# A change to a kernel

A Trainium2 kernel in raw Bass. Each change is traced through the code before it is run; then its result is given, and at the end why.

## The inputs

From the reference program:

~~~python
D_MODEL = 1024
BATCH = 1
SEQ = 256
DEPTH = 2
GRID_W = 64
CTX_LEN = 256
HEAD_DIM = 64
MIX_WIDTH = D_MODEL
FOURIER_GROUPS = 4
FOURIER_WIDTH = MIX_WIDTH // 4
FOURIER_GROUP_DIM = FOURIER_WIDTH // FOURIER_GROUPS
GQA_HEADS = (MIX_WIDTH // 2) // HEAD_DIM
GQA_KV_HEADS = GQA_HEADS // 4
NA_HEADS = (MIX_WIDTH // 4) // HEAD_DIM
NA_WIN_H = 8
NA_WIN_W = 16
Q_BLOCK = 128
ROPE_THETA = 10000.0
ROPE_PAIRS_PER_AXIS = HEAD_DIM // 4
D_FF = 256 * math.ceil(8 * D_MODEL / 3 / 256)
N_BRANCHES = 3
N_MOD = 9
EPS = 1e-6
GQA_Q_WIDTH = GQA_HEADS * HEAD_DIM
GQA_KV_WIDTH = GQA_KV_HEADS * HEAD_DIM
NA_WIDTH = NA_HEADS * HEAD_DIM
PROJ_SPLITS = tuple(int(v) for v in np.cumsum([FOURIER_WIDTH, GQA_Q_WIDTH, GQA_KV_WIDTH, GQA_KV_WIDTH, NA_WIDTH, NA_WIDTH, NA_WIDTH]))
IN_PROJ_WIDTH = PROJ_SPLITS[-1] + N_BRANCHES * D_MODEL
kernel_name = "hybrid_gated_mixer_dit_block"
_drawn_inputs = setup_inputs
def setup_inputs(seed: int = 0) -> dict:
    key = jax.random.key(seed)
    ks = jax.random.split(key, 24)
    f32 = jnp.float32
    L, D = DEPTH, D_MODEL
    def w(k, shape, fan_in, gain=1.0):
        return (gain * fan_in ** -0.5) * jax.random.normal(k, shape, f32)
    def g(k, shape):
        return 1.0 + 0.02 * jax.random.normal(k, shape, f32)
    return {
        "x": jax.random.normal(ks[0], (BATCH, SEQ, D), f32),
        "c": jax.random.normal(ks[1], (BATCH, D), f32),
        "ctx": jax.random.normal(ks[2], (BATCH, CTX_LEN, D), f32),
        "c_ctx": jax.random.normal(ks[3], (D,), f32),
        "mod_w": w(ks[4], (L, D, N_MOD * D), D, 0.5),
        "mod_b": 0.01 * jax.random.normal(ks[5], (L, N_MOD * D), f32),
        "norm_ffn1": g(ks[6], (L, D)),
        "ffn1_w_in": w(ks[7], (L, D, 2 * D_FF), D),
        "ffn1_w_out": w(ks[8], (L, D_FF, D), D_FF),
        "norm_mix": g(ks[9], (L, D)),
        "w_in": w(ks[10], (L, D, IN_PROJ_WIDTH), D),
        "q_norm": g(ks[11], (L, HEAD_DIM)),
        "k_norm": g(ks[12], (L, HEAD_DIM)),
        "na_rpb": 0.1 * jax.random.normal(ks[13], (L, NA_HEADS, 2 * NA_WIN_H - 1, 2 * NA_WIN_W - 1), f32),
        "w_fourier": w(ks[14], (L, FOURIER_WIDTH, D), FOURIER_WIDTH),
        "w_gqa_out": w(ks[15], (L, GQA_Q_WIDTH, D), GQA_Q_WIDTH),
        "w_na_out": w(ks[16], (L, NA_WIDTH, D), NA_WIDTH),
        "w_o": w(ks[17], (L, D, D), D),
        "norm_ffn2": g(ks[18], (L, D)),
        "ffn2_w_in": w(ks[19], (L, D, 2 * D_FF), D),
        "ffn2_w_out": w(ks[20], (L, D_FF, D), D_FF),
        "final_norm": g(ks[21], (D,)),
    }
def setup_inputs(seed=0):
    import zlib
    import numpy as np
    out = dict(_drawn_inputs(seed))
    spreads = {}
    factors = {'mod_b': 5.071,
     'norm_ffn1': 8.0,
     'norm_mix': 8.0,
     'q_norm': 8.0,
     'k_norm': 8.0,
     'na_rpb': 8.0,
     'norm_ffn2': 8.0,
     'final_norm': 2.756}
    for name, (base, spread) in spreads.items():
        noise = np.random.default_rng([zlib.crc32(name.encode()), seed]).standard_normal(out[name].shape)
        drawn = base * np.exp(spread * noise) if base else spread * noise
        out[name] = __import__('jax').numpy.asarray(drawn.astype(out[name].dtype))
    for name, factor in factors.items():
        out[name] = (out[name] * factor).astype(out[name].dtype)
    return out
~~~

## The kernel

This version passes the check below. Parts that the changes do not touch are left out, as marked.

~~~python
from contextlib import ExitStack
import numpy as np
import concourse.bass as bass
from concourse import mybir
F32 = mybir.dt.float32
F32R = mybir.dt.float32r
ALU = mybir.AluOpType
ACT = mybir.ActivationFunctionType
AX_X = mybir.AxisListType.X
P = 128
D = 1024
DC = D // P
SEQ = 256
CTX = 256
TOK = SEQ + CTX
TT = SEQ // P
DEPTH = 2
GRID_W = 64
ROWS = SEQ // GRID_W
HD = 64
KV_HEADS = 2
GQA_CHUNKS = 4
NA_HEADS = 4
WIN_H, WIN_W = 8, 16
D_FF = 2816
FH = D_FF // P // 2
FW = 256
FG = 64
N_MOD = 9
MODC = N_MOD * DC
# ... lines 31 to 33 left out
MG = 512
MK = 4
MGC = MG // P
N_START = 4
RING = 4
LO_SPLIT = 4
U_GAP = 16
V_MODB, V_N1, V_NM, V_N2, V_FIN, V_C, V_CC, V_QN, V_KN, V_ROWS = 0, 72, 80, 88, 96, 104, 112, 120, 121, 122
class Phase:
    def __init__(self, plan, steps, kd, w=None):
        self.nu, self.steps, self.kd = len(kd), steps, kd
        self.w = w or [1] * len(kd)
        self.g0 = plan["g"]
# ... lines 47 to 50 left out
    def at(self, j, c, i=0, per=0):
        q = self.nu * c + j
        slot = (self.g0 + q) % RING
        if self.steps == 1:
            same = [self.w[jj] for jj in range(j + 1) if (j - jj) % RING == 0]
            return slot, self.g0 + q, self.base[slot] + 16 * sum(same)
        turns = self.nu * per // RING
        return slot, self.g0 + q + self.nu * per * i, self.base[slot] + 16 * self.w[j] * (q // RING + 1 + turns * i)
def build(nc, t, out):
    ctx = ExitStack()
    sem = {}
    def S(name):
        if name not in sem:
            sem[name] = ctx.enter_context(nc.semaphore(name))
        return sem[name]
    def place(st, name, shape, dt=F32):
        return st.enter_context(nc.sbuf_tensor(name, shape, dt))
# ... lines 68 to 75 left out
    FFN_IN, FFN_OUT = [8, 8], [6, 5]
    phases = {}
# ... lines 78 to 86 left out
    order = list(phases)
# ... lines 88 to 91 left out
    def norm_tokens(k):
        return TOK if k < 5 else SEQ
    BG_PARTS = {(0, 1): {("in", 0): 5, ("out", 0): 4, ("in", 1): 5, ("out", 1): 2}, (0, 2): {("in", 0): 4, ("in", 1): 4},
# ... lines 95 to 101 stand in the diff
        first = N_START * MG + s * WIDE
        parts, at = [], 0
        while at < WIDE:
            l, col = divmod(first + at, N_COLS)
            n = min(WIDE - at, N_COLS - col)
            parts.append((at, l, col, n))
# ... lines 108 to 119 left out
    def between(l):
        nk0, nk1, nq0, nq1, nv0, nv1 = (("head", FILL0 + i) for i in range(6))
        g0, g1, g2 = (("gate", j) for j in range(3))
# ... lines 123 to 136 left out
    u_hi = sb("u_hi", [P, DC, TOK], F32R)
    u_lo = sb("u_lo", [P, DC, TOK], F32R)
# ... lines 139 to 145 left out
    tmp = sb("tmp", [P, 4, TOK])
    mod_part = sb("mod_part", [P, MG])
    ident = sb("ident", [P, P])
# ... lines 149 to 152 left out
    vec = sb("vec", [P, DEPTH, V_ROWS])
    sil = sb("sil", [P, DC, 32])
    modcol = sb("modcol", [P, DEPTH, 2, MODC])
    colA = sb("colA", [P, 6, 2, DC])
    colB = sb("colB", [P, 6, 2, DC])
    colG = sb("colG", [P, 6, 2, DC])
    eps_col = sb("eps_col", [P, 1])
    shift_sum = sb("shift_sum", [P, 2, 2])
# ... lines 161 to 167 left out
    with ExitStack() as st:
# ... lines 169 to 173 left out
        mod_w = place(st, "mod_w", [P, 2, WIDE])
# ... lines 175 to 182 left out
    with ExitStack() as st:
        tok_rows = place(st, "tok_rows", [P, 2 * TT, D])
        mod_first = place(st, "mod_first", [P, N_START, DC, MG])
# ... lines 186 to 188 left out
    with ExitStack() as st:
        cat_hi = place(st, "cat_hi", [P, DC, TOK], F32R)
        cat_lo = place(st, "cat_lo", [P, DC, TOK], F32R)
        with ExitStack() as st2:
# ... lines 193 to 195 left out
            bias = place(st2, "bias", [P, TT, NA_HEADS, SEQ])
# ... lines 197 to 214 left out
    def y_cols(d):
        return tmp[:].rearrange("p a (b n) -> p (a b) n", n=SEQ)[:, d, :].rearrange("p a n -> p (a n)")
    def head_sq(c, n):
# ... lines 218 to 226 stand in the diff
    const_loaded = S("const_loaded")
    def wait(eng, s, value):
# ... lines 229 to 238 stand in the diff
        elif n - lo == 1:
            body(lo)
    def bodies(eng, n, body, mods, peel=False):
# ... lines 242 to 246 left out
    def finished(ph, j, c, i=0, per=0):
        return ph.at(j, c, i, per)[1] + 1
    def ffn_step(l, f, half):
        return ((2 * l + f - 1) * 2 + half) * FH
    def out_step(l, f, half=0):
# ... lines 252 to 257 left out
    def phase_of(k):
        l, w = divmod(k, 3)
        return phases[((l, 1, "in", 0), (l, "head"), (l, 2, "in", 0))[w]]
    def bodies_of_mods(l, f, part, half):
        parts = BG_PARTS.get((l, f), {})
        if (part, half) not in parts:
# ... lines 264 to 272 left out
    def first_bank(k):
        l, w = divmod(k, 3)
        return 0 if w == 1 else 2 * (ffn_step(l, (1, 0, 2)[w], 0) % 2)
# ... lines 276 to 279 left out
    def first_operand(k, v, cols=slice(0, SEQ)):
        if v:
            return u_hi[:, :, SEQ:TOK], u_lo[:, :, SEQ:TOK]
        return tuple(a[:, :, cols] for a in first_x(k))
# ... lines 284 to 289 left out
    def u_lo_of(k):
        return lo_half(norm_tokens(k), u_hi, u_lo)
# ... lines 292 to 297 left out
    def _(sp):
        sp.dma_start(ident[:], t["c_ident"]).then_inc(ident_loaded, 16)
        sp.dma_start(vec_rows[:], t["vec_rows"]).then_inc(vec_loaded, 16)
        for s in range(2):
            rows = (t["x"], t["ctx"])[s]
# ... lines 303 to 314 stand in the diff
                load(phases[order[0]], [(0, P, 0, DC, t["ffn1_w_in"][0].rearrange("(k p) c -> p k c", p=P)[:, :, col:col + P])], j, c, 0, 2)
        load_first(0)
# ... lines 317 to 319 left out
        for G in range(2, N_START):
            load_first(G)
        for key in order:
            ph = phases[key]
            l = key[0]
            if len(key) == 4:
                _, f, part, half = key
                w = t[f"ffn{f}_w_in"][l] if part == "in" else t[f"ffn{f}_w_out"][l]
                w = w.rearrange("(k p) c -> p k c", p=P)
                if part == "in":
                    def body(i, steps=2):
                        for c in range(steps):
                            if ph.g0 == 0 and isinstance(i, int) and i == 0:
                                continue
# ... lines 334 to 340 stand in the diff
                        for c in range(2):
                            for j in range(2):
                                k0, n = half * FH + j * FFN_OUT[0], FFN_OUT[j]
                                load(ph, [(0, P, 0, n, w[:, k0:k0 + n, bass.ds(c * P + i * (2 * P), P)])], j, c, i, 2)
                    turns(sp, DC // 2, body)
            elif key[1] == "head":
                w = t["w_in"][l].rearrange("(k p) c -> p k c", p=P)
                for idx, (kind, col) in enumerate(HEAD):
                    if kind == "q":
                        srcs = [(0, P, 0, DC, w[:, :, COL_Q + HD * h:COL_Q + HD * h + HD]) for h in (col, col + GQA_CHUNKS)]
                        slot, g, _ = ph.at(idx, 0)
                        wait(sp, S("w_lo_ready"), (g - RING + 1) * 2)
                        for up in (0, 1):
                            sp.dma_start(w_raw[:, slot, :, HD * up:HD * up + HD], srcs[up][4]).then_inc(w_loaded[slot], 16)
                    else:
                        load(ph, [(0, P, 0, DC, w[:, :, col:col + P])], idx, 0)
            elif key[1] == "gate":
# ... lines 358 to 361 left out
                def body(i):
                    for j in range(3):
                        load(ph, [(0, P, 0, DC, w[:, :, bass.ds(COL_GATE + j * D + i * P, P)])], j, 0, i, 1)
                    cols = bass.ds(i * P, P)
                    load(ph, [(HD, P, 2, 6, wg[1][:, :, cols]), (0, HD, 2, 6, wg[0][:, :, cols]),
                              (0, P, 0, 2, wf[:, :, cols]), (0, P, 6, 8, wn[:, :, cols])], 3, 0, i, 1)
# ... lines 368 to 370 left out
                def body(i):
                    for c in range(2):
                        for j in range(2):
                            load(ph, [(0, P, 0, DC, w[:, :, bass.ds((2 * c + j) * P + i * (4 * P), P)])], j, c, i, 2)
                turns(sp, 2, body)
        for a in range(TT):
            sp.wait_ge(S("y_rows_act"), a + 1)
            sp.wait_ge(S("y_rows_dve"), a + 1)
            sp.dma_start(out[a * P:a * P + P, :], y_rows[:, a, :]).then_inc(S("stored"), 16)
        sp.wait_ge(S("stored"), 16 * TT)
    @block.gpsimd
    def _(pool):
        for dst, name in ((head_mean, "c_head_mean"), (rope_swap, "c_rope_swap"), (band, "c_band")):
            pool.dma_start(dst[:], t[name]).then_inc(const_loaded, 16)
        pool.memset(ones_mean[:], 1.0 / D).then_inc(S("ones_set"), 1)
# ... lines 386 to 396 stand in the diff
            ph = phases[key]
            l = key[0]
# ... lines 399 to 408 stand in the diff
            elif key[1] == "head":
                for idx in range(len(HEAD)):
                    lo(ph, idx, 0)
            elif key[1] == "gate":
                turns(pool, DC, lambda i: [lo(ph, j, 0, i, 1) for j in range(4)])
# ... lines 414 to 416 left out
    def _(act):
        def hi(ph, j, c, i=0, per=0):
            slot, g, loaded = ph.at(j, c, i, per)
            n = ph.kd[j]
            act.wait_ge(w_loaded[slot], loaded)
            wait(act, S("w_used"), g - RING + 1)
            act.activation(w_hi[:, slot, 0:n, :], w_raw[:, slot, 0:n, :], ACT.Copy).then_inc(S("w_hi_ready"), 1)
# ... lines 424 to 434 left out
        def first_scaled(k, m, i=0):
            act.wait_ge(S("x_done"), x_count(k) + m + 1 + i * 2)
            for v in range(norm_tokens(k) // SEQ):
                cols = slice(SEQ * v, SEQ * v + SEQ)
# ... lines 439 to 442 left out
        def root_of(k):
            n = norm_tokens(k) // P
            act.wait_ge(S("ms_ready"), k)
            act.activation(root[:, 0:n], bank[:, 4, 0:n], ACT.Sqrt, bias=eps_col[:, 0:1]).then_inc(S("root_ready"), 1)
        def norm(k, key=None):
            n = norm_tokens(k)
            if k:
                ph = phases[key]
                root_of(k)
                for q in (3,) if k % 3 == 2 else (2, 3):
                    hi(ph, q % ph.nu, q // ph.nu)
# ... lines 454 to 463 stand in the diff
                        if d < DC - 1:
                            act.wait_ge(S("first_used"), (DC - 1) * (k - 1) + d + 1)
# ... lines 466 to 473 stand in the diff
                act.wait_ge(S("rstd_spread"), k + 1)
                act.activation(rstd[:, 0:n], bank[:, 5, 0:n], ACT.Copy).then_inc(S("rstd_copied"), 1)
                for q in (4, 5) if n == TOK else (5,):
                    hi(ph, q % ph.nu, q // ph.nu)
        def load_mod(G):
            act.wait_ge(S("mod_mm"), 2 * G)
            s, b = wide_of(G)
            for par in range(2):
                for at, l, col, n in wide_parts(s):
                    w = t["mod_w"][l].rearrange("(k p) c -> p k c", p=P)
                    act.dma_start(mod_w[:, par, at:at + n], w[:, 2 * b + par, col:col + n]).then_inc(mod_loaded[par], 16)
        def copy_mod(G):
            act.wait_ge(S("mod_mm"), 2 * G + 2)
            wait(act, S("mod_turned"), G)
            act.activation(mod_part[:], bank[:, 6, :], ACT.Copy).then_inc(S("mod_copied"), 1)
        def ffn(l, f):
# ... lines 490 to 498 left out
            for half in (0, 1):
# ... lines 500 to 512 left out
                def first_silu():
                    act.wait_ge(S("gate_scaled"), 2 * l + f - 1)
                    for v in range(n // SEQ):
                        cols = slice(SEQ * v, SEQ * v + SEQ)
                        last = act.activation(sg[:, s0 % 2, cols], sg[:, s0 % 2, cols], ACT.Silu, bias=shift_sum[:, 1, v:v + 1])
                    last.then_inc(S("silu_ready"), 1)
                def body(i):
                    start = half == 0 and isinstance(i, int) and i == 0
                    for c in range(2):
                        if start and c == 0:
                            if not k:
                                for j in range(2):
                                    hi(ph, j, 2)
                        elif not start:
                            for j in range(2):
                                hi(ph, j, c + 1, i, 2)
                        if c == 1:
                            next_mod(mods, i)
                        if start and c == 0 and k:
                            first_silu()
                        else:
                            silu(c + i * 2, c, i)
# ... lines 535 to 541 left out
                def body(i, tail=False):
                    for c in range(2):
                        if not (tail and c == 1):
                            for j in range(2):
                                hi(ph, j, c + 1, i, 2)
                        if tail and c == 0 and following(key):
                            first_hi(following(key))
                        if c == 1:
                            next_mod(mods, i)
                        if half == 1:
                            square_at(m0 + c + i * 2, DC * (nxt - 1) + c + i * 2, c, c + i * 2, norm_tokens(nxt))
                            if nxt < 6:
                                first_scaled(nxt, c, i)
# ... lines 555 to 560 left out
        for a in range(2 * TT):
            act.wait_ge(rows_loaded[a // TT], 16)
            act.activation(u_lo[:, 2 * a:2 * a + 2, :].rearrange("p a n -> p (a n)"), tok_rows[:, a, :], ACT.Square,
                           accum_out=row_sq[:, a:a + 1]).then_inc(S("row_sq_done"), 1)
        act.wait_ge(S("ones_set"), 3)
        act.wait_ge(S("row_sq_done"), 2 * TT)
# ... lines 567 to 573 stand in the diff
            wait(act, S("o_ready"), job0[l] // 2)
            act.wait_ge(S("mod_mm"), 2 * BG_BASE[l, 1] + 2 * BG_COUNT[l, 1])
            act.dma_start(dft_chan[:], t["c_dft_chan"]).then_inc(S("dft_loaded"), 16)
            act.dma_start(dft_tok[:], t["c_dft_tok"]).then_inc(S("dft_loaded"), 16)
            norm(norm_of(l, 0), (l, "head"))
            ph = phases[l, "head"]
            act.wait_ge(S("u_ready"), DC * (norm_of(l, 0) + 1))
            act.dma_start(rope_cs, t["c_rope"]).then_inc(S("rope_loaded"), 16)
            act.dma_start(bias[:], t["na_bias"][l]).then_inc(S("bias_loaded"), 16)
# ... lines 583 to 626 left out
            def exps(q):
                kind, c, up, s = js[q]
                J = job0[l] + q
# ... lines 630 to 636 left out
            def copy_pt(q):
                J = job0[l] + q
# ... lines 639 to 678 left out
            def body(i, last=False):
                hi(ph, 2, 0, i, 1)
                gate(i, 0)
                hi(ph, 3, 0, i, 1)
                gate(i, 1)
                if not last:
                    hi(ph, 0, 1, i, 1)
                    gate(i, 2)
                    hi(ph, 1, 1, i, 1)
                else:
                    first_hi((l, "wo"))
                    gate(i, 2)
# ... lines 691 to 709 left out
        act.activation(root[:, 0:TT], bank[:, 4, 0:TT], ACT.Sqrt, bias=eps_col[:, 0:1]).then_inc(S("root_ready"), 1)
        act.wait_ge(S("row_rstd"), 1)
        for a in range(TT):
            act.wait_ge(S("yt_first"), a + 1)
            act.activation(y_rows[:, a, 0:512], bank[:, 2 * a, :], ACT.Copy, scale=rstd[:, a:a + 1]).then_inc(S("y_rows_act"), 1)
    @block.vector
    def _(dve):
        chain = [0]
        def link(ins):
# ... lines 719 to 741 stand in the diff
                o = 3 * DC * w + 2 * DC
                link(dve.tensor_tensor(colG[:, k, v, :], modcol[:, l, v, o:o + DC], vec[:, l, o:o + DC], ALU.add))
                if w != 1:
                    link(dve.tensor_scalar(colG[:, k, v, :], colG[:, k, v, :], 0.5, None, ALU.mult))
        def add_squares(Q, par, n):
            dve.wait_ge(S("sq_ready"), Q + 1)
            wait(dve, S("ssq_added"), Q)
            dve.tensor_tensor(ssq[:, 0:n], ssq[:, 0:n], sq[:, par, 0:n], ALU.add).then_inc(S("ssq_added"), 1)
        def first_split(k, m, i=0):
            dve.wait_ge(S("first_hi_done"), DC * (k - 1) + m + 1 + i * 2)
            for v in range(norm_tokens(k) // SEQ):
                xs = x[:, bass.ds(m + i * 2, 1), SEQ * v:SEQ * v + SEQ].rearrange("p a n -> p (a n)")
                hs, ls = (a[:, bass.ds(m + i * 2, 1)].rearrange("p a n -> p (a n)") for a in first_operand(k, v))
                last = dve.scalar_tensor_tensor(out=ls, in0=xs, scalar=colA[:, k, v, bass.ds(m + i * 2, 1)], in1=hs.bitcast(F32),
                                                op0=ALU.mult, op1=ALU.subtract)
            last.then_inc(S("first_u_ready"), 1)
        def rstd_of(k):
            n = norm_tokens(k)
            tiles = n // P
            dve.wait_ge(S("root_ready"), k + 1)
# ... lines 762 to 801 stand in the diff
            dve.tensor_reduce(modcol[:, layer, :, bass.ds(group * MGC, MGC)], parts, AX_X, ALU.add).then_inc(S("mod_kept"), 1)
        def wide_extract(mods, i):
            if not (mods and i in mods and wide_of(mods[i])[1] == DC // 2 - 1):
                return
            G = mods[i]
            dve.wait_ge(S("mod_mm"), 2 * G + 2)
            link(dve.transpose(mod_part[:], bank[:, 6, :]))
            rows = mod_part[:].rearrange("p (a r) -> p r a", r=32)[:, 0:2]
            parts = wide_parts(wide_of(G)[0])
# ... lines 811 to 814 left out
            last.then_inc(S("mod_kept"), 1)
# ... lines 816 to 825 left out
        def update(done, b, m, k, n):
            dve.wait_ge(S("w_used"), done)
            for v in range(n // SEQ):
                cols = slice(SEQ * v, SEQ * v + SEQ)
# ... lines 830 to 833 left out
        def ffn(l, f):
# ... lines 835 to 837 left out
            for half in (0, 1):
# ... lines 839 to 858 left out
                def first_hidden():
                    b = s0 % 2
                    dve.wait_ge(S("w_used"), finished(phases[l, f, "in", 0], 1, 0))
                    for u, (dst, done) in ((1, (sg, "gate_scaled")), (0, (hf, "up_scaled"))):
                        for v in range(n // SEQ):
                            cols = slice(SEQ * v, SEQ * v + SEQ)
# ... lines 865 to 868 left out
                    for v in range(n // SEQ):
                        cols = slice(SEQ * v, SEQ * v + SEQ)
# ... lines 871 to 874 left out
                def body(i):
                    start = half == 0 and isinstance(i, int) and i == 0
                    if start and k:
                        first_hidden()
                    else:
                        hidden(0 + i * 2, 0, i)
                    hidden(1 + i * 2, 1, i)
                    wide_extract(mods, i)
# ... lines 883 to 894 left out
                def body(i):
                    for c in range(2):
# ... lines 897 to 901 left out
                        if half == 1:
# ... lines 903 to 905 left out
                            else:
                                m = c + i * 2
                                dve.wait_ge(S("x_done"), m0 + m + 1)
                                dve.tensor_scalar(y_cols(bass.ds(m, 1)), x[:, bass.ds(m, 1), 0:SEQ].rearrange("p a n -> p (a n)"),
                                                  vec[:, 0, bass.ds(V_FIN + m, 1)], None, ALU.mult).then_inc(S("y_ready_t"), 1)
# ... lines 911 to 917 left out
        dve.tensor_copy(vec[:], vec_bank).then_inc(S("vec_ready"), 1)
        dve.wait_ge(S("vec_ready"), 1)
        link(dve.tensor_scalar(gq[:], vec[:, :, V_QN], HD ** -0.5, None, ALU.mult))
        for d in range(DC):
            if d == DC - 2:
# ... lines 923 to 935 stand in the diff
            norm(k)
            def raw(c):
                idx = QK[c]
                n = head_tokens(l, HEAD[idx][0])
                dve.wait_ge(S("w_used"), finished(phases[l, "head"], idx, 0))
                if c < 2:
                    for v in range(n // SEQ):
                        cols = slice(SEQ * v, SEQ * v + SEQ)
                        last = dve.tensor_tensor(qk[:, c, cols], first_half(k, idx, v), rstd[:, cols], ALU.mult)
                    link(last)
                    for v in range(n // SEQ):
                        cols = slice(SEQ * v, SEQ * v + SEQ)
# ... lines 948 to 964 left out
            def mask_bias(j):
                dve.wait_ge(S("bias_loaded"), 16 * (l + 1))
                part = bias[:, j // 2, 2 * (j % 2):2 * (j % 2) + 2, :].rearrange("p h (i k) -> p (h i) k", k=GRID_W)
# ... lines 968 to 980 left out
            per = 2 if l == DEPTH - 1 else 4
            def maximum(q):
                kind, c, up, s = js[q]
                J = job0[l] + q
# ... lines 985 to 1012 left out
            def normalise(q):
                kind, c, up, s = js[q]
                J = job0[l] + q
# ... lines 1016 to 1022 left out
            def copy_pt(q):
                kind, c, up, s = js[q]
                J = job0[l] + q
# ... lines 1026 to 1054 left out
            def body(i):
                dve.wait_ge(S("sig_ready"), 3 * MG0 + 3 + i * 3)
                dve.wait_ge(S("w_used"), finished(phases[key], 3, 0, i, 1))
                for j in range(3):
                    gates = first_sig(j, n) if isinstance(i, int) and i == 0 else sig[:, j, 0:n]
                    last = dve.tensor_tensor(tmp[:, j, 0:n], bank[:, 3 + j, 0:n], gates, ALU.mult)
                last.then_inc(S("prod_done"), 1)
                dve.wait_ge(S("prod_done"), MG0 + 1 + i)
                dve.tensor_tensor(tmp[:, 3, 0:n], tmp[:, 0, 0:n], tmp[:, 1, 0:n], ALU.add).then_inc(S("sum_step"), 1)
                dve.wait_ge(S("sum_step"), 2 * MG0 + 1 + i * 2)
                dve.tensor_tensor(tmp[:, 3, 0:n], tmp[:, 3, 0:n], tmp[:, 2, 0:n], ALU.add).then_inc(S("sum_step"), 1)
                dve.wait_ge(S("sum_step"), 2 * MG0 + 2 + i * 2)
                ms = mg_hi[:, bass.ds(i, 1), 0:n].rearrange("p a n -> p (a n)")
                dve.tensor_copy(ms, tmp[:, 3, 0:n]).then_inc(S("mg_hi_done"), 1)
                dve.wait_ge(S("mg_hi_done"), MG0 + 1 + i)
                dve.tensor_tensor(mg_lo[:, bass.ds(i, 1), 0:n].rearrange("p a n -> p (a n)"), tmp[:, 3, 0:n],
                                  ms.bitcast(F32), ALU.subtract).then_inc(S("mg_ready"), 1)
# ... lines 1072 to 1091 left out
    def _(pe):
        def products(ph, j, c, i, per, dst, hi_, lo_, k0, n, start, stop, k_wait=None, both_in=None):
            slot, g, _ = ph.at(j, c, i, per)
# ... lines 1095 to 1106 left out
        def three(dst, slot, kk, hi_, lo_, ka, n, start, stop):
            return three_of(dst, slot, kk, hi_[:, ka, 0:n], lo_[:, ka, 0:n], start, stop)
# ... lines 1109 to 1117 left out
        def pair(ph, units, dsts, n, k, first=True):
            early = first and k > 0
            slots, goals = [], []
            for (j, c) in units:
                slot, g, _ = ph.at(j, c)
# ... lines 1123 to 1126 left out
            for kk in range(DC):
# ... lines 1128 to 1133 left out
                for u, (s, d, nn) in enumerate(zip(slots, dsts, n)):
# ... lines 1135 to 1145 left out
                    if kk == DC - 1:
                        last.then_inc(S("w_used"), 1)
                if early:
                    if kk < DC - 1:
                        last.then_inc(S("first_used"), 1)
                    if kk == MEAN_AT[sum(n)]:
                        mean_square(k)
                    if kk == SPREAD_AT[sum(n)]:
# ... lines 1154 to 1183 stand in the diff
                last = pe.matmul(bank[:, 4, a:a + 1], ssq[:, P * a:P * a + P], ones_mean[:, 0:1], start=True, stop=True)
            last.then_inc(S("ms_ready"), 1)
        def spread(k):
            n = norm_tokens(k)
            pe.wait_ge(S("rstd_diag"), k + 1)
# ... lines 1189 to 1196 stand in the diff
                last.then_inc(S("mod_mm"), 1)
        def wide_rounds(G):
            s, b = wide_of(G)
            if b == 0:
                pe.wait_ge(S("mod_copied"), N_START)
                pe.wait_ge(S("mod_kept"), N_START + s)
            for par in range(2):
                pe.wait_ge(mod_loaded[par], wide_loads(G))
# ... lines 1205 to 1209 left out
        def mod_turn(G):
            pe.wait_ge(S("mod_copied"), G + 1)
            wait(pe, S("mod_kept"), G)
            for a in range(MGC):
                last = pe.transpose(bank[:, 7, P * a:P * a + P], mod_part[:, P * a:P * a + P], ident[:])
            last.then_inc(S("mod_turned"), 1)
# ... lines 1216 to 1235 left out
                def body(i):
                    if half == 0 and not k and isinstance(i, int) and i == 0:
                        start_pairs(n)
                        return
                    for c in range(2):
                        hidden(c + i * 2, c, i)
                        if c == 0 and mods and i in mods:
                            wide_rounds(mods[i])
# ... lines 1244 to 1248 left out
                def body(i):
                    for c in range(2):
                        pe.wait_ge(S("x_done"), m0 - 1 + c + i * 2)
                        for j in range(2):
                            def hidden_wait(kc):
                                if kc == 0:
                                    pe.wait_ge(S("h_ready"), s0 + FH - 2)
                                elif kc >= FH - 2:
                                    pe.wait_ge(S("h_ready"), s0 + kc + 1)
                            products(ph, j, c, i, 2, bank[:, 4 + c, 0:n], h_hi, lo_half(n, h_hi, h_lo), j * FFN_OUT[0], n,
                                     j == 0, j == 1, hidden_wait if c == 0 else None,
                                     4 + c if folded_unit(l, f, half, i, c) else None)
                        if c == 0 and mods and i in mods:
                            wide_rounds(mods[i])
# ... lines 1263 to 1271 left out
        def turn_x(d):
            wait(pe, S("x_done"), d - 2)
# ... lines 1274 to 1279 stand in the diff
        for d in range(DC - 2):
            turn_x(d)
        pe.wait_ge(S("sil_ready"), 1)
        mod_rounds(0)
        for d in range(DC - 2, DC):
            turn_x(d)
# ... lines 1286 to 1292 stand in the diff
            pe.wait_ge(S("mod_kept"), mods_done(l, 1))
            ph = phases[l, "head"]
            nh = len(HEAD)
            pe.wait_ge(const_loaded, 16 * 3)
            def statistics(c):
                n = head_tokens(l, HEAD[QK[c]][0])
                pe.wait_ge(S("qk_sq"), 5 * l + c + 1)
                wait(pe, S("qk_root"), 5 * l + c)
                pe.matmul(bank[:, 4, 0:n], head_mean[:], head_sq(c, n), start=True, stop=True).then_inc(S("qk_ms"), 1)
            def swap(c):
                pe.wait_ge(S("qk_normed"), 5 * l + c + 1)
                wait(pe, S("qk_ready"), 5 * l + c)
# ... lines 1305 to 1404 left out
            def transposes(q):
                kind, c, up, s = js[q]
                J = job0[l] + q
# ... lines 1408 to 1460 left out
            def body(i):
                for j in range(3):
                    if isinstance(i, int) and i == 0:
                        continue
                    wait(pe, S("sig_ready"), 3 * MG0 + j - 2 + i * 3)
                    products(ph, j, 0, i, 1, bank[:, j, 0:n], u_hi, u_lo, 0, n, True, True)
                wait(pe, S("prod_done"), MG0 + i)
                if isinstance(i, int):
                    pe.wait_ge(S("cat_ready"), DC * (l + 1))
                slot, g, _ = ph.at(3, 0, i, 1)
                pe.wait_ge(S("w_lo_ready"), g * 2 + 2)
                for b, (k0, k1) in enumerate(((0, 2), (2, 6), (6, 8))):
                    for kk in range(k0, k1):
                        last = three(bank[:, 3 + b, 0:n], slot, kk, cat_hi, cat_lo, kk, n, kk == k0, kk == k1 - 1)
                last.then_inc(S("w_used"), 1)
# ... lines 1476 to 1529 left out
    norm = 1.0 / np.sqrt(SEQ * FG)
    both = np.stack([np.cos(b) * norm, -np.sin(b) * norm])
# ... lines 1532 to 1555 left out
        rows = [a["mod_b"][l], a["norm_ffn1"][l], a["norm_mix"][l], a["norm_ffn2"][l], a["final_norm"], a["c"][0], a["c_ctx"],
                a["q_norm"][l], a["q_norm"][l], a["k_norm"][l], a["k_norm"][l]]
# ... lines 1558 to 1568 left out
~~~

## The check

Each version is built for the chip and then run in the instruction-level simulator with its race detector on. The run must end, and the outputs must be finite and agree with the reference within bounds. A version can fail by a data race, a semaphore race, a deadlock, NaN or inf, wrong values, a read of memory that it has not written, or a refusal by the build. The simulator fills memory that was never written with NaN and refuses most reads of bytes that still belong to an earlier tile. The race detector takes semaphore waits and drains, with what follows from them, as order. Queue order serves between TensorE's matmuls and transposes, except in the row-tile case below; on another engine it does not order a compute instruction's write after an earlier compute instruction's read, whatever the distance. It also counts as data races, when nothing orders them, two engines on one PSUM bank and 32-partition quadrant, reads included; two matmuls from different row tiles of one tiling mode into one bank and quadrant; and two Pool instructions in which different Q7 cores both read or both write the same 16 partitions, the cores being counted from each operand's start partition. A wait on an engine's compute instruction covers its earlier compute instructions. Most reads of SBUF or PSUM bytes last written under another tensor's name are refused, padding included.

## Change 1, to the kernel above

~~~diff
--- before.py
+++ after.py
@@ -95,7 +95,7 @@
                 (1, 1): {("in", 0): 4, ("in", 1): 4}}
     BG_COUNT = {k: sum(v.values()) for k, v in BG_PARTS.items()}
     BG_BASE = {k: N_START + sum(BG_COUNT[o] for o in BG_COUNT if o < k) for k in BG_COUNT}
-    START_GROUPS = (0, 2, 1, 3)
+    START_GROUPS = (2, 0, 3, 1)
     N_COLS = N_MOD * D
     WIDE = 4 * MG
     def wide_parts(s):
@@ -218,9 +218,13 @@
         return (sq[:, 0, 0:n], sq[:, 1, 0:n], tmp[:, 2, 0:n])[c % 3]
     bank = ctx.enter_context(nc.psum_tensor("bank", [P, 8, 512], F32))
     vec_bank = bank[:, 4, 0:DEPTH * V_ROWS].rearrange("p (l r) -> p l r", l=DEPTH)
+    START_BANKS = ((2, 0), (3, 3), (7, 7), (6, 6))
+    def scaled_chunk(k, d, v):
+        cols = slice(SEQ * v, SEQ * v + SEQ)
+        return bank[:, START_BANKS[d][v], cols] if k == 0 and d < DC // 2 else tmp[:, d % 3, cols]
     w_loaded = [S(f"w_loaded{i}") for i in range(RING)]
     mod_loaded = [S(f"mod_loaded{i}") for i in range(2)]
-    first_loaded = [S(f"first_loaded{i}") for i in range(N_START)]
+    first_loaded = [S(f"first_loaded{i}") for i in range(2 * N_START)]
     rows_loaded = [S(f"rows_loaded{i}") for i in range(2)]
     vec_loaded = S("vec_loaded")
     ident_loaded = S("ident_loaded")
@@ -229,10 +233,9 @@
         if not (isinstance(value, int) and value <= 0):
             eng.wait_ge(s, value)
     def turns(eng, n, body, peel=False):
-        lo = 0
-        if peel:
-            body(0)
-            lo = 1
+        lo = int(peel)
+        for q in range(lo):
+            body(q)
         if n - lo > 1:
             with eng.Fori(lo, n) as i:
                 body(i)
@@ -303,12 +306,18 @@
             sp.dma_start(tok_rows[:, TT * s:TT * s + TT, :], rows.rearrange("(a p) d -> p a d", p=P)).then_inc(rows_loaded[s], 16)
         def load(ph, srcs, j, c, i=0, per=0):
             slot, g, _ = ph.at(j, c, i, per)
-            wait(sp, S("w_lo_ready"), (g - RING + 1) * 2)
+            if isinstance(g, int) and RING <= g < 2 * RING:
+                sp.wait_ge(S("w_lo_ready"), (g - RING) // 2 * 4 + 4)
+            else:
+                wait(sp, S("w_lo_ready"), (g - RING + 1) * 2)
             for p0, p1, k0, k1, src in srcs:
                 sp.dma_start(w_raw[p0:p1, slot, k0:k1, :], src).then_inc(w_loaded[slot], 16)
         def load_first(G):
             g = START_GROUPS[G]
-            sp.dma_start(mod_first[:, g], t["mod_w"][0].rearrange("(k p) c -> p k c", p=P)[:, :, MG * g:MG * g + MG]).then_inc(first_loaded[G], 16)
+            w = t["mod_w"][0].rearrange("(k p) c -> p k c", p=P)
+            for kh in range(2):
+                ks = slice(MK * kh, MK * kh + MK)
+                sp.dma_start(mod_first[:, g, ks], w[:, ks, MG * g:MG * g + MG]).then_inc(first_loaded[2 * G + kh], 16)
         def load_early(c):
             for j in range(2):
                 col = j * D_FF + c * P
@@ -334,7 +343,7 @@
                             for j in range(2):
                                 col = j * D_FF + (half * FH + c) * P + i * (2 * P)
                                 load(ph, [(0, P, 0, DC, w[:, :, bass.ds(col, P)])], j, c, i, 2)
-                    turns(sp, FH // 2, body, peel=ph.g0 == 0)
+                    turns(sp, FH // 2, body, peel=2 if ph.g0 == 0 else 0)
                     body(FH // 2, 1)
                 else:
                     def body(i):
@@ -386,11 +395,11 @@
         pool.memset(ones_f[:], 1.0).then_inc(S("ones_set"), 1)
         pool.memset(eps_col[:], EPS).then_inc(S("ones_set"), 1)
         pool.memset(sil[:], 0.0).then_inc(S("sil_cleared"), 1)
-        def lo(ph, j, c, i=0, per=0):
+        def lo(ph, j, c, i=0, per=0, parts=(0, 1)):
             slot, g, _ = ph.at(j, c, i, per)
             n = ph.kd[j]
             pool.wait_ge(S("w_hi_ready"), g + 1)
-            for k0, k1 in ((0, LO_SPLIT), (LO_SPLIT, n)):
+            for k0, k1 in [((0, LO_SPLIT), (LO_SPLIT, n))[q] for q in parts]:
                 pool.tensor_tensor(w_lo[:, slot, k0:k1, :], w_raw[:, slot, k0:k1, :], w_hi[:, slot, k0:k1, :].bitcast(F32),
                                    ALU.subtract).then_inc(S("w_lo_ready"), 1)
         for key in order:
@@ -399,10 +408,15 @@
             if len(key) == 4:
                 def body(i, steps=2):
                     for c in range(steps):
+                        if ph.g0 == 0 and isinstance(i, int) and i == 0:
+                            for part in range(2):
+                                for j in range(2):
+                                    lo(ph, j, c, parts=(part,))
+                            continue
                         for j in range(2):
                             lo(ph, j, c, i, 2)
                 if key[2] == "in":
-                    turns(pool, FH // 2, body)
+                    turns(pool, FH // 2, body, peel=ph.g0 == 0)
                     body(FH // 2, 1)
                 else:
                     turns(pool, DC // 2, body)
@@ -454,10 +468,11 @@
             for d in range(DC):
                 if k == 0 and d == DC // 2:
                     for G in range(2, N_START):
-                        hi(phases[order[0]], G - 2, 1)
                         copy_mod(G)
                     load_mod(BG_BASE[0, 1])
                 q = DC * k + d
+                if k == 0 and d % (DC // 2) == 0:
+                    act.wait_ge(S("start_shift"), 2 * d // DC + 1)
                 act.wait_ge(S("t_ready"), q + 1)
                 for v in range(n // SEQ):
                     if k and SEQ * v + SEQ == n:
@@ -466,8 +481,12 @@
                         else:
                             act.wait_ge(S("w_used"), finished(ph, 1 % ph.nu, 1 // ph.nu))
                     cols = slice(SEQ * v, SEQ * v + SEQ)
-                    last = act.activation(u_hi[:, d, cols], tmp[:, d % 3, cols], ACT.Identity, bias=colB[:, k, v, d:d + 1])
+                    last = act.activation(u_hi[:, d, cols], scaled_chunk(k, d, v), ACT.Identity, bias=colB[:, k, v, d:d + 1])
+                    if k == 0 and d == 0 and v == 0:
+                        last.then_inc(S("u_hi_stream"), 1)
                 last.then_inc(S("u_hi_done"), 1)
+                if k == 0 and d in (0, 2, 3):
+                    hi(phases[order[0]], d % 2 if d else 1, d // 2)
                 if k and n == SEQ and d == DC - 3:
                     hi(ph, 4 % ph.nu, 4 // ph.nu)
             if k:
@@ -567,7 +586,7 @@
         act.activation(root[:, 0:2 * TT], row_sq[:], ACT.Sqrt, bias=eps_col[:, 0:1], scale=1.0 / D).then_inc(S("root_ready"), 1)
         for G in range(2):
             copy_mod(G)
-            hi(phases[order[0]], G, 0)
+        hi(phases[order[0]], 0, 0)
         norm(0)
         for l in range(DEPTH):
             ffn(l, 1)
@@ -719,23 +738,29 @@
             chain[0] += 1
             ins.then_inc(S("dve_chain"), 1)
             dve.wait_ge(S("dve_chain"), chain[0])
-        def columns_norm(k, d0=0, d1=DC):
+        def columns_scale(k, d0=0, d1=DC):
             l, w = k // 3, k % 3
-            b0, b1 = 3 * DC * w + d0, 3 * DC * w + d1
-            a0, a1 = b0 + DC, b1 + DC
+            a0, a1 = 3 * DC * w + DC + d0, 3 * DC * w + DC + d1
             both = lambda cols: cols.unsqueeze(1).to_broadcast([P, 2, d1 - d0])
             rows = vec if k else vec_bank
             gain = rows[:, l, V_N1 + DC * w + d0:V_N1 + DC * w + d1]
-            dve.tensor_tensor(colB[:, k, :, d0:d1], modcol[:, l, :, b0:b1], both(rows[:, l, b0:b1]), ALU.add)
             link(dve.tensor_tensor(colA[:, k, :, d0:d1], modcol[:, l, :, a0:a1], both(rows[:, l, a0:a1]), ALU.add))
             link(dve.scalar_tensor_tensor(out=colA[:, k, :, d0:d1], in0=colA[:, k, :, d0:d1], scalar=1.0, in1=both(gain),
                                           op0=ALU.add, op1=ALU.mult))
-            if k:
-                shift = colB[:, k].rearrange("p v d -> p d v")
-                shift_hi, shift_lo = first_operand(k, 0, slice(SEQ, SEQ + 2))
-                link(dve.tensor_copy(shift_hi, shift))
-                dve.tensor_tensor(shift_lo, shift, shift_hi.bitcast(F32), ALU.subtract)\
-                   .then_inc(S("shift_ready"), 1)
+        def columns_shift(k, d0=0, d1=DC):
+            l, w = k // 3, k % 3
+            b0, b1 = 3 * DC * w + d0, 3 * DC * w + d1
+            rows = vec if k else vec_bank
+            return dve.tensor_tensor(colB[:, k, :, d0:d1], modcol[:, l, :, b0:b1],
+                                     rows[:, l, b0:b1].unsqueeze(1).to_broadcast([P, 2, d1 - d0]), ALU.add)
+        def columns_norm(k):
+            columns_shift(k)
+            columns_scale(k)
+            shift = colB[:, k].rearrange("p v d -> p d v")
+            shift_hi, shift_lo = first_operand(k, 0, slice(SEQ, SEQ + 2))
+            link(dve.tensor_copy(shift_hi, shift))
+            dve.tensor_tensor(shift_lo, shift, shift_hi.bitcast(F32), ALU.subtract)\
+               .then_inc(S("shift_ready"), 1)
         def columns_gate(k):
             l, w = k // 3, k % 3
             for v in range(2):
@@ -762,40 +787,75 @@
             link(dve.reciprocal(rstd_col[:, 0:tiles], root[:, 0:tiles]))
             dve.tensor_tensor(rstd[:, 0:n].rearrange("p (a t) -> p a t", t=P), ident[:].unsqueeze(1).to_broadcast([P, tiles, P]),
                               rstd_col[:, 0:tiles].unsqueeze(2).to_broadcast([P, tiles, P]), ALU.mult).then_inc(S("rstd_diag"), 1)
+        def scale(k, d, v):
+            cols = slice(SEQ * v, SEQ * v + SEQ)
+            return dve.scalar_tensor_tensor(out=scaled_chunk(k, d, v), in0=x[:, d, cols], scalar=colA[:, k, v, d:d + 1],
+                                            in1=bank[:, 5, cols], op0=ALU.mult, op1=ALU.mult)
+        def remainder(k, d, v):
+            cols = slice(SEQ * v, SEQ * v + SEQ)
+            return dve.scalar_tensor_tensor(out=u_lo_of(k)[:, d, cols], in0=scaled_chunk(k, d, v), scalar=colB[:, k, v, d:d + 1],
+                                            in1=u_hi[:, d, cols].bitcast(F32), op0=ALU.add, op1=ALU.subtract)
+        def start_norm():
+            def scaled(d, vs=(0, 1)):
+                if d >= DC // 2 + 1:
+                    dve.wait_ge(S("u_ready"), d - 2)
+                for v in vs:
+                    last = scale(0, d, v)
+                if vs[-1] == 1:
+                    last.then_inc(S("t_ready"), 1)
+            def left(d):
+                for v in range(2):
+                    if d == 0 and v == 0:
+                        dve.wait_ge(S("u_hi_stream"), 1)
+                    else:
+                        dve.wait_ge(S("u_hi_done"), d + 1)
+                    last = remainder(0, d, v)
+                last.then_inc(S("u_ready"), 1)
+            half = DC // 2
+            dve.wait_ge(S("rstd_spread"), 1)
+            start_scale(0)
+            scaled(0)
+            scaled(1)
+            start_shift(0)
+            scaled(2, (0,))
+            left(0)
+            scaled(2, (1,))
+            scaled(3, (0,))
+            left(1)
+            scaled(3, (1,))
+            left(2)
+            left(3)
+            start_scale(1)
+            scaled(half)
+            start_shift(1)
+            for d in range(half, DC):
+                if d + 1 < DC:
+                    scaled(d + 1)
+                left(d)
         def norm(k):
             n = norm_tokens(k)
-            if k:
-                rstd_of(k)
+            rstd_of(k)
             dve.wait_ge(S("rstd_spread"), k + 1)
-            def scale(d):
+            def scaled(d):
                 if d >= 3:
                     dve.wait_ge(S("u_ready"), DC * k + d - 2)
                 for v in range(n // SEQ):
-                    cols = slice(SEQ * v, SEQ * v + SEQ)
-                    last = dve.scalar_tensor_tensor(out=tmp[:, d % 3, cols], in0=x[:, d, cols], scalar=colA[:, k, v, d:d + 1],
-                                                    in1=bank[:, 5, cols], op0=ALU.mult, op1=ALU.mult)
+                    last = scale(k, d, v)
                 last.then_inc(S("t_ready"), 1)
-            scale(0)
+            scaled(0)
             for d in range(DC):
                 q = DC * k + d
-                halfway = k == 0 and d == DC // 2 - 1
-                if d + 1 < DC and not halfway:
-                    scale(d + 1)
+                if d + 1 < DC:
+                    scaled(d + 1)
                 dve.wait_ge(S("u_hi_done"), q + 1)
                 for v in range(n // SEQ):
-                    cols = slice(SEQ * v, SEQ * v + SEQ)
-                    last = dve.scalar_tensor_tensor(out=u_lo_of(k)[:, d, cols], in0=tmp[:, d % 3, cols], scalar=colB[:, k, v, d:d + 1],
-                                                    in1=u_hi[:, d, cols].bitcast(F32), op0=ALU.add, op1=ALU.subtract)
+                    last = remainder(k, d, v)
                 last.then_inc(S("u_ready"), 1)
-                if halfway:
-                    start_columns(1)
-                    scale(d + 1)
-            if k:
-                dve.wait_ge(S("rstd_copied"), k)
-                ph = phase_of(k)
-                dve.wait_ge(S("w_used"), finished(ph, 1 % ph.nu, 1 // ph.nu))
-                b = first_bank(k)
-                link(dve.tensor_copy(shift_sum[:], bank[:, b:b + 2, SEQ:SEQ + 2]))
+            dve.wait_ge(S("rstd_copied"), k)
+            ph = phase_of(k)
+            dve.wait_ge(S("w_used"), finished(ph, 1 % ph.nu, 1 // ph.nu))
+            b = first_bank(k)
+            link(dve.tensor_copy(shift_sum[:], bank[:, b:b + 2, SEQ:SEQ + 2]))
         def mod_extract(G, layer, group):
             dve.wait_ge(S("mod_turned"), G + 1)
             parts = bank[:, 7, :].rearrange("p (a j r) -> p r a j", a=MGC, j=4)[:, 0:2]
@@ -923,13 +983,15 @@
                 rstd_of(0)
             dve.wait_ge(S("x_turned"), d + 1)
             dve.tensor_copy(x[:, d, :], bank[:, d % 3, :]).then_inc(S("x_done"), 1)
-        def start_columns(h):
-            for G in range(2 * h, 2 * h + 2):
-                mod_extract(G, 0, START_GROUPS[G])
+        def start_scale(h):
+            mod_extract(2 * h, 0, START_GROUPS[2 * h])
+            dve.wait_ge(S("mod_kept"), 2 * h + 1)
+            columns_scale(0, DC // 2 * h, DC // 2 * h + DC // 2)
+        def start_shift(h):
+            mod_extract(2 * h + 1, 0, START_GROUPS[2 * h + 1])
             dve.wait_ge(S("mod_kept"), 2 * h + 2)
-            columns_norm(0, DC // 2 * h, DC // 2 * h + DC // 2)
-        start_columns(0)
-        norm(0)
+            columns_shift(0, DC // 2 * h, DC // 2 * h + DC // 2).then_inc(S("start_shift"), 1)
+        start_norm()
         for l in range(DEPTH):
             ffn(l, 1)
             k = norm_of(l, 0)
@@ -1154,30 +1216,31 @@
                         spread(k)
         def start_pairs(n):
             ph = phases[order[0]]
-            def half_pair(c, kk0, between=()):
-                slots = []
+            def part(c, j, kk):
+                slot, g, _ = ph.at(j, c)
+                pe.wait_ge(S("w_lo_ready"), 4 * c + j + (3 if kk >= LO_SPLIT else 1))
+                pe.wait_ge(S("u_ready"), kk + 1)
+                last = three(bank[:, 2 * c + j, 0:n], slot, kk, u_hi, u_lo, kk, n, kk == 0, kk == DC - 1)
+                if kk == DC - 1:
+                    last.then_inc(S("w_used"), 1)
+            for j, kk in ((0, 0), (0, 1), (1, 0), (1, 1), (0, 2), (1, 2), (0, 3), (1, 3)):
+                part(0, j, kk)
+            mod_rounds(2)
+            for kk in range(DC // 2):
+                if kk == 2:
+                    mod_turn(2)
+                    mod_rounds(3)
+                if kk == 3:
+                    mod_turn(3)
                 for j in range(2):
-                    slot, g, _ = ph.at(j, c)
-                    pe.wait_ge(S("w_lo_ready"), g * 2 + (2 if kk0 else 1))
-                    slots.append(slot)
-                for kk in range(kk0, kk0 + DC // 2):
-                    pe.wait_ge(S("u_ready"), kk + 1)
-                    for j, s in enumerate(slots):
-                        last = three(bank[:, 2 * c + j, 0:n], s, kk, u_hi, u_lo, kk, n, kk == 0, kk == DC - 1)
-                        if kk == DC - 1:
-                            last.then_inc(S("w_used"), 1)
-                    for step in between[kk - kk0:kk - kk0 + 1]:
-                        step()
-            def second_round():
-                mod_rounds(2)
-            def third_round():
-                mod_turn(2)
-                mod_rounds(3)
-            half_pair(0, 0, (lambda: None, second_round, third_round, lambda: mod_turn(3)))
-            half_pair(1, 0)
-            half_pair(0, DC // 2)
+                    part(1, j, kk)
+            for kk in range(DC // 2, DC):
+                for j in range(2):
+                    part(0, j, kk)
             wide_rounds(BG_BASE[0, 1])
-            half_pair(1, DC // 2)
+            for kk in range(DC // 2, DC):
+                for j in range(2):
+                    part(1, j, kk)
         def mean_square(k):
             pe.wait_ge(S("ssq_added"), DC * k)
             for a in range(norm_tokens(k) // P):
@@ -1189,8 +1252,8 @@
             pe.matmul(bank[:, 5, 0:n], ones_f[:], rstd[:, 0:n], start=True, stop=True).then_inc(S("rstd_spread"), 1)
         def mod_rounds(G):
             wait(pe, S("mod_copied"), G)
-            pe.wait_ge(first_loaded[G], 16)
             for kh in range(2):
+                pe.wait_ge(first_loaded[2 * G + kh], 16)
                 w = mod_first[:, START_GROUPS[G], MK * kh:MK * kh + MK, :]
                 for j in range(MK):
                     last = pe.matmul(bank[32 * j:32 * j + 32, 6, :], sil[:, MK * kh + j, :], w[:, j, :], start=kh == 0, stop=kh == 1)
@@ -1274,6 +1337,10 @@
             for a in range(2 * TT):
                 last = pe.transpose(bank[:, d % 3, P * a:P * a + P], tok_rows[:, a, P * d:P * d + P], ident[:])
             last.then_inc(S("x_turned"), 1)
+        def warm(count):
+            pe.wait_ge(S("x_done"), DC)
+            for _ in range(count):
+                pe.matmul(bank[:, 1, 0:SEQ], ident[:], tok_rows[:, 0, 0:SEQ], start=True, stop=True)
         pe.wait_ge(S("vec_ready"), 1)
         pe.wait_ge(S("ones_set"), 3)
         pe.wait_ge(S("ones_r_set"), 1)
@@ -1286,7 +1353,9 @@
         spread(0)
         mod_turn(0)
         mod_rounds(1)
+        warm(1)
         mod_turn(1)
+        warm(3)
         for l in range(DEPTH):
             ffn(l, 1)
             k = norm_of(l, 0)
~~~

### Trace

1. Hunks in order.
- `START_GROUPS` becomes (2, 0, 3, 1): scale groups before shift groups.
- `START_BANKS`, `scaled_chunk`: for k=0, d<4 the scaled chunk moves from `tmp` to PSUM banks 2/0, 3/3, 7/7, 6/6; `first_loaded` grows to 8.
- `turns`: `peel` is a count.
- SP `load`: new `w_lo_ready` value for g in 4..7; `load_first` split in two DMAs.
- SP peel 2; Pool `lo` gets `parts`, first trip ordered by part.
- ACT `norm`: `start_shift` wait, reads `scaled_chunk`, `u_hi_stream`, `hi` calls moved.
- DVE: `columns_scale`, `columns_shift`, `start_norm`, `start_scale`, `start_shift`.
- PE: `start_pairs` reordered; `mod_rounds` waits per half; `warm` writes bank 1.

2. `w_lo_ready`. Pool's first trip: c=0 gives 1 (g0 part 0), 2 (g1 part 0), 3 (g0 part 1), 4 (g1 part 1); c=1 gives 5 to 8 for g2, g3. PE waits `4 * c + j + (3 if kk >= LO_SPLIT else 1)`: c=0, j=1, kk<4 is 2; c=1, j=0, kk≥4 is 7; both match. SP: g=4,5 wait 4; g=6,7 wait 8; g=8 waits 10, the usual order again. The peel of 2 makes g an int for i=1. Counts agree.

3. ACT `hi` order: (0,0) before the norm; d=0 gives (1,0); d=2 gives `d % 2`=0, c=1; d=3 gives (1,1). That is g=0,1,2,3, matching `w_hi_ready` g+1.

4. Modulation indices. `start_scale(0)` extracts group 2, `modcol` columns 8 to 11, and `a0, a1` = 8, 12. `start_shift(0)` extracts group 0, columns 0 to 3 = `b0, b1`. h=1: groups 3 and 1, columns 12 to 15 and 4 to 7. `first_loaded[2 * G + kh]` pairs with slice `ks`. ACT waits `start_shift` 1 at d=0, 2 at d=4, before reading `colB`. Data flow is right.

5. Legality. `scale` has one PSUM input (bank 5) and an fp32 PSUM output; `remainder` has one PSUM input. The Trainium skill, "PSUM — Partial Sum Buffer", allows one PSUM tensor input per VectorE instruction and 4-byte writes, and warns that two engines on one bank and quadrant collide even on disjoint columns or as two readers. `last.then_inc(S("u_hi_stream"), 1)` is on v=0, `u_hi_done` on v=1: separate instructions.

6. Chunk 0, banks 2 and 0. Do earlier users overlap? `x_done` copies are DVE's own reads of `bank[:, d % 3, :]`, d=5 on bank 2, d=6 on bank 0. Those are reads followed by a write on the same engine, which queue order does not close. Between them DVE waits `mod_turned` ≥ 1 (covers PE up to `mod_turn(0)`) and `mod_kept`, then `link`: these wait on later DVE instructions, which cover the earlier ones. Closed by `dve.wait_ge(S("mod_kept"), 2 * h + 1)`. ACT reads bank 2 and bank 0 after `t_ready` 1. `left(0)` v=0 reads bank 2 after `u_hi_stream`, while ACT reads bank 0; v=1 waits `u_hi_done` 1. PE writes bank 0 after `u_ready` 1, which is on the last of those reads.

7. Chunk 1, bank 3. Written by `scaled(1)`. ACT reads after `t_ready` 2; `left(1)` after `u_hi_done` 2. Earlier PE users of bank 3 would precede `mod_turn(0)`. PE first writes banks 2 and 3 at `part(1, j, 0)`, after `part(0, 1, 3)` waited `u_ready` 4. Ordered.

8. Chunk 2, bank 7. PE's `mod_turn(1)` is waited by `mod_extract(1)`; DVE's reduce read is followed by `dve.wait_ge(S("mod_kept"), 2 * h + 2)`, so `scaled(2, (0,))` comes after it. `t_ready` 3 is on v=1; ACT reads then; `left(2)` waits `u_hi_done` 3. `mod_turn(2)` overwrites bank 7 after `u_ready` 4. No overlap.

9. Chunk 3, bank 6. Does `scaled(3, (0,))` race with `mod_rounds(1)` or `copy_mod(1)`? `mod_turn(1)` waited `mod_copied` 2, and DVE waited `mod_turned` 2, so both precede. Its DVE neighbours use banks 7 and 3; ACT at that time reads bank 3 or 7. ACT reads bank 6 after `t_ready` 4; `left(3)` waits `u_hi_done` 4; `mod_rounds(2)` follows `part(0, 0, 3)`, which waited `u_ready` 4. This chain holds. While DVE runs `left(2)` on bank 7, ACT is on bank 6: different banks.

10. `warm`. It waits `x_done` 8, covering the last read of bank 1 (d=7). Does another engine use bank 1 then? `START_BANKS` omits it; `vec_bank` is bank 4. `part(0, 1, 0)` follows in TensorE queue order with `kk == 0` as start. `ident` and `tok_rows` were read by earlier transposes. `tok_rows` shares space with later tensors; their writers depend on later PE increments, which cover these matmuls. The allocations at lines 169 to 188 are partly left out.

11. Chunks 4 to 7 in `tmp`: slots 1, 2, 0, 1. `scaled(7)` overwrites slot 1 after `u_ready` 5, set by `left(4)`, which waited `u_hi_done` 5. `u_ready` 3 and 4 for d=5, 6 are already met. Bank 5 is only read by DVE.

12. `colA`/`colB` on DVE. `columns_scale` is linked. `left(0)` v=0 reads `colB` after `u_hi_stream`, whose ACT instruction followed the `start_shift` wait; `left(4)` likewise through `u_hi_done` 5 and `start_shift` 2. For k>0 the shift op is followed by linked ops that cover it.

13. `vec_bank` in bank 4 is read by DVE until `start_shift(1)`. PE's banks in `start_pairs` are 0 to 3, 6, 7. `wide_rounds` at b=0 waits `mod_copied` 4 and `mod_kept` 4; bank 6 only.

14. Deadlock. ACT `copy_mod(2)` at d=4 needs `mod_mm` 6; `mod_rounds(2)` needs `u_ready` 4, `w_lo_ready` 2, `first_loaded[4..5]`. `part(1, j, 0)` needs `w_lo_ready` 5, 6, from `hi` at d=2, 3, with Pool's 3 and 4 needing only `w_hi_ready` 2. `mod_turn(2)` needs `mod_copied` 3 and `mod_kept` 2. `copy_mod(3)` waits `mod_mm` 8 and `mod_turned` 3, both issued at kk=2. `mod_turn(3)` waits `mod_kept` 3, from `start_scale(1)`, after `left(3)`. `load_mod` waits `mod_mm` 8. ACT then waits `start_shift` 2, which needs `mod_turned` 4, at kk=3 needing nothing later from ACT. In the first half `hi(1,0)` needs slot 1 loaded; lines 317 to 319, the order of the early loads, are left out. No cycle appears in the printed lines.

15. Removed waits. `half_pair`'s waits return in `part`. The single `first_loaded` wait became two. Each new semaphore has one incrementer: `u_hi_stream` once, `start_shift` twice in DVE order, each load semaphore one DMA. `ph.at` targets are unchanged by peeling: with i=1 as an int the same formula applies. `mod_part` is rewritten by `copy_mod(G)` after `mod_turned` G, as needed.

16. No fault follows from the printed lines. The riskiest new access is DVE's write of chunk 3 into bank 6, between `copy_mod(1)` and `mod_rounds(2)`; it is closed by the `mod_turned` 2 wait in `mod_extract` before it and by `pe.wait_ge(S("u_ready"), kk + 1)` at kk=3 after it. A residual risk lies in a bank race involving left-out code. The forecast is a pass.

Verdict before the run: it passes the check (chance of passing: 80 in 100).

### Result

The version passed the check. It also gave the right result on a Trainium2 chip.

## Why change 1 passed

A near version failed with a data race:

~~~text
PsumBankConflict: PSUM bank conflict (core 0): DVE READ(bank) and the earlier Activation READ(bank) both use PSUM bank 2, partitions 0-31, and nothing orders them: the earlier instruction is Activation instruction #11 and engine DVE is only synchronized with Activation instructions through #10.
Prior Instruction I-1966 : ACT Activation out=[dt.float32r@u_hi_set+256:[[4096, 128], [1, 256]]] in=[dt.float32@bank_set+1280:[[4096, 128], [1, 256]], dt.float32@colB_set+8:[[96, 128], [1, 1]], 1, 0] func=ActivationFunctionType.Identity  update:S[u_hi_done]++1
[cut]
~~~

From that version to this one:

~~~diff
--- before.py
+++ after.py
@@ -219,7 +219,8 @@
     bank = ctx.enter_context(nc.psum_tensor("bank", [P, 8, 512], F32))
     vec_bank = bank[:, 4, 0:DEPTH * V_ROWS].rearrange("p (l r) -> p l r", l=DEPTH)
-    START_BANKS = (2, 3, 7, 6)
-    def scaled_chunk(k, d):
-        return bank[:, START_BANKS[d], :] if k == 0 and d < DC // 2 else tmp[:, d % 3, :]
+    START_BANKS = ((2, 0), (3, 3), (7, 7), (6, 6))
+    def scaled_chunk(k, d, v):
+        cols = slice(SEQ * v, SEQ * v + SEQ)
+        return bank[:, START_BANKS[d][v], cols] if k == 0 and d < DC // 2 else tmp[:, d % 3, cols]
     w_loaded = [S(f"w_loaded{i}") for i in range(RING)]
     mod_loaded = [S(f"mod_loaded{i}") for i in range(2)]
@@ -481,6 +482,6 @@
                             act.wait_ge(S("w_used"), finished(ph, 1 % ph.nu, 1 // ph.nu))
                     cols = slice(SEQ * v, SEQ * v + SEQ)
-                    last = act.activation(u_hi[:, d, cols], scaled_chunk(k, d)[:, cols], ACT.Identity, bias=colB[:, k, v, d:d + 1])
-                    if k == 0 and v == 0:
+                    last = act.activation(u_hi[:, d, cols], scaled_chunk(k, d, v), ACT.Identity, bias=colB[:, k, v, d:d + 1])
+                    if k == 0 and d == 0 and v == 0:
                         last.then_inc(S("u_hi_stream"), 1)
                 last.then_inc(S("u_hi_done"), 1)
@@ -789,9 +790,9 @@
         def scale(k, d, v):
             cols = slice(SEQ * v, SEQ * v + SEQ)
-            return dve.scalar_tensor_tensor(out=scaled_chunk(k, d)[:, cols], in0=x[:, d, cols], scalar=colA[:, k, v, d:d + 1],
+            return dve.scalar_tensor_tensor(out=scaled_chunk(k, d, v), in0=x[:, d, cols], scalar=colA[:, k, v, d:d + 1],
                                             in1=bank[:, 5, cols], op0=ALU.mult, op1=ALU.mult)
         def remainder(k, d, v):
             cols = slice(SEQ * v, SEQ * v + SEQ)
-            return dve.scalar_tensor_tensor(out=u_lo_of(k)[:, d, cols], in0=scaled_chunk(k, d)[:, cols], scalar=colB[:, k, v, d:d + 1],
+            return dve.scalar_tensor_tensor(out=u_lo_of(k)[:, d, cols], in0=scaled_chunk(k, d, v), scalar=colB[:, k, v, d:d + 1],
                                             in1=u_hi[:, d, cols].bitcast(F32), op0=ALU.add, op1=ALU.subtract)
         def start_norm():
@@ -804,8 +805,11 @@
                     last.then_inc(S("t_ready"), 1)
             def left(d):
-                dve.wait_ge(S("u_hi_stream"), d + 1)
-                remainder(0, d, 0)
-                dve.wait_ge(S("u_hi_done"), d + 1)
-                remainder(0, d, 1).then_inc(S("u_ready"), 1)
+                for v in range(2):
+                    if d == 0 and v == 0:
+                        dve.wait_ge(S("u_hi_stream"), 1)
+                    else:
+                        dve.wait_ge(S("u_hi_done"), d + 1)
+                    last = remainder(0, d, v)
+                last.then_inc(S("u_ready"), 1)
             half = DC // 2
             dve.wait_ge(S("rstd_spread"), 1)
@@ -1337,5 +1341,5 @@
             pe.wait_ge(S("x_done"), DC)
             for _ in range(count):
-                pe.matmul(bank[:, 0, 0:SEQ], ident[:], tok_rows[:, 0, 0:SEQ], start=True, stop=True)
+                pe.matmul(bank[:, 1, 0:SEQ], ident[:], tok_rows[:, 0, 0:SEQ], start=True, stop=True)
         pe.wait_ge(S("vec_ready"), 1)
         pe.wait_ge(S("ones_set"), 3)
~~~

The weakest place is chunk 0 of the first norm, where DVE starts its remainder before ACT has finished the chunk: `dve.wait_ge(S("u_hi_stream"), 1)` covers only ACT's v=0 instruction. The rule is in the Trainium skill, "PSUM — Partial Sum Buffer": two engines on one bank and quadrant collide, two readers and disjoint columns included. The message reports two readers on bank 2, partitions 0-31.

The near version had `START_BANKS = (2, 3, 7, 6)`, both halves of chunk 0 in bank 2. The message's prior instruction is ACT reading `bank_set+1280` (2 × 512 + 256, the v=1 half of bank 2) with `u_hi_done`; DVE was synchronized only through #10, the instruction just before it, which in ACT's loop is the v=0 activation carrying `u_hi_stream`. The DVE side of the message is cut, but `remainder(0, d, 0)` at d=0 is the only printed DVE read of bank 2 that follows the `u_hi_stream` wait and precedes the `u_hi_done` wait.

This version holds by `START_BANKS = ((2, 0), (3, 3), (7, 7), (6, 6))`: the v=1 half of chunk 0 lies in bank 0 while DVE reads bank 2. Chunks 1 to 3 share a bank between halves, and there `left` waits `u_hi_done` d + 1 before both reads. `warm` moved to bank 1, which `START_BANKS` omits, since bank 0 now holds data; leaving it on bank 0 is not run.

The trace in hindsight. Step 6 decided it: `left(0)` v=0 reads bank 2 after `u_hi_stream` while ACT reads bank 0, the pair whose sharing of bank 2 failed in the near version. Steps 7 to 9 closed chunks 1 to 3 by `u_hi_done` 2, 3, 4 and `u_ready` 4. Steps 7 (earlier users of bank 3), 10 (allocations around `tok_rows`), 11 (earlier readers of bank 5) and 14 (order of the early loads) rested on left-out lines. The pass settles those doubts and step 16's residual bank race for the check; the chip run gave the right result.

To carry over. When a change moves a staging tile from SBUF into PSUM and lets DVE start on one half while ACT still reads the other, check that the halves lie in different banks or that DVE waits for ACT's last read of that bank; disjoint columns and read against read still conflict.
